# A change to a kernel

A Trainium2 kernel in Tile for eight cores. Each change is traced through the code before it is run; then its result is given, and at the end why.

## The inputs

From the reference program:

~~~python
D_MODEL = 2048
BATCH = 1
SEQ = 512
DEPTH = 1
ATTN_HEADS = 8
ATTN_QK_DIM = 64
ATTN_V_DIM = 2 * ATTN_QK_DIM
ATTN_QK_WIDTH = ATTN_HEADS * 2 * ATTN_QK_DIM
ATTN_WIDTH = ATTN_HEADS * ATTN_V_DIM
Q_BLOCK = 128
MLSTM_HEADS = 4
MLSTM_QK_DIM = 128
MLSTM_V_DIM = 256
MLSTM_QK_WIDTH = MLSTM_HEADS * MLSTM_QK_DIM
MLSTM_WIDTH = MLSTM_HEADS * MLSTM_V_DIM
CONV_WIDTH = 4
CHUNK = 64
N_MEM = 256
CROSS_HEADS = 4
CROSS_HEAD_DIM = 128
CROSS_WIDTH = CROSS_HEADS * CROSS_HEAD_DIM
D_FF = 4 * D_MODEL
EPS = 1e-6
IN_WIDTHS = (ATTN_QK_WIDTH, ATTN_QK_WIDTH, ATTN_WIDTH, 2 * MLSTM_QK_WIDTH, MLSTM_WIDTH, MLSTM_WIDTH, MLSTM_HEADS, MLSTM_HEADS, D_MODEL, D_MODEL)
IN_WIDTH = sum(IN_WIDTHS)
kernel_name = "hybrid_diffattn_mlstm_gated_block"
_drawn_inputs = setup_float32
def setup_float32(seed: int = 0) -> dict:
    key = jax.random.key(0)
    ks = iter(jax.random.split(key, 40))
    f32 = jnp.float32
    def normal(shape, scale):
        return jax.random.normal(next(ks), shape, f32) * scale
    def gain(shape):
        return 1.0 + normal(shape, 0.02)
    L = DEPTH
    return {
        "x": normal((BATCH, SEQ, D_MODEL), 1.0),
        "mem": normal((BATCH, N_MEM, D_MODEL), 1.0),
        "norm_mix": gain((L, D_MODEL)),
        "w_in": normal((L, D_MODEL, IN_WIDTH), D_MODEL ** -0.5),
        "b_igate": normal((L, MLSTM_HEADS), 0.1),
        "b_fgate": jnp.broadcast_to(jnp.linspace(3.0, 6.0, MLSTM_HEADS, dtype=f32), (L, MLSTM_HEADS)) + normal((L, MLSTM_HEADS), 0.1),
        "conv_w": normal((L, CONV_WIDTH, 2 * MLSTM_QK_WIDTH), CONV_WIDTH ** -0.5),
        "conv_b": normal((L, 2 * MLSTM_QK_WIDTH), 0.02),
        "lam_q1": normal((L, ATTN_QK_DIM), 0.1),
        "lam_k1": normal((L, ATTN_QK_DIM), 0.1),
        "lam_q2": normal((L, ATTN_QK_DIM), 0.1),
        "lam_k2": normal((L, ATTN_QK_DIM), 0.1),
        "attn_norm": gain((L, ATTN_V_DIM)),
        "mlstm_norm": gain((L, MLSTM_WIDTH)),
        "w_attn_br": normal((L, ATTN_WIDTH, D_MODEL), ATTN_WIDTH ** -0.5),
        "w_mlstm_br": normal((L, MLSTM_WIDTH, D_MODEL), MLSTM_WIDTH ** -0.5),
        "w_out": normal((L, D_MODEL, D_MODEL), D_MODEL ** -0.5),
        "norm_cross": gain((L, D_MODEL)),
        "norm_mem": gain((L, D_MODEL)),
        "w_cq": normal((L, D_MODEL, CROSS_WIDTH), D_MODEL ** -0.5),
        "w_ckv": normal((L, D_MODEL, 2 * CROSS_WIDTH), D_MODEL ** -0.5),
        "w_co": normal((L, CROSS_WIDTH, D_MODEL), CROSS_WIDTH ** -0.5),
        "norm_mlp": gain((L, D_MODEL)),
        "w_up": normal((L, D_MODEL, D_FF), D_MODEL ** -0.5),
        "w_down": normal((L, D_FF, D_MODEL), D_FF ** -0.5),
        "norm_final": gain((D_MODEL,)),
    }
def setup_float32(seed=0):
    import zlib
    import numpy as np
    out = dict(_drawn_inputs(seed))
    spreads = {}
    factors = {'norm_mix': 3.127,
     'b_igate': 64.0,
     'conv_b': 8.0,
     'lam_k1': 8.0,
     'lam_q2': 8.0,
     'attn_norm': 7.312,
     'mlstm_norm': 8.0,
     'norm_cross': 8.0,
     'norm_mem': 8.0,
     'norm_mlp': 9.848,
     'norm_final': 7.45}
    for name, (base, spread) in spreads.items():
        noise = np.random.default_rng([zlib.crc32(name.encode()), seed]).standard_normal(out[name].shape)
        drawn = base * np.exp(spread * noise) if base else spread * noise
        out[name] = __import__('jax').numpy.asarray(drawn.astype(out[name].dtype))
    for name, factor in factors.items():
        out[name] = (out[name] * factor).astype(out[name].dtype)
    return out
def setup_inputs():
    return {k: jnp.asarray(v).astype(jnp.bfloat16) for k, v in setup_float32(0).items()}
~~~

## The kernel

This version passes the check below. Parts that the changes do not touch are left out, as marked.

~~~python
from contextlib import ExitStack, contextmanager
import numpy as np
import concourse.bass as bass
import concourse.tile as tile
from concourse import mybir
F = mybir.ActivationFunctionType
A = mybir.AluOpType
AX = mybir.AxisListType
BF = mybir.dt.bfloat16
FH = mybir.dt.float16
F32 = mybir.dt.float32
D, S, NK = 2048, 512, 16
EPS = 1e-6
ALL8 = ("core_a", "core_b", "hbm")
G8 = [list(range(8))]
NEG = -1.0e30
O_AQ, O_AK, O_AV, O_MQK, O_MV, O_MO, O_MI, O_MF, O_GA, O_GM = 0, 1024, 2048, 3072, 4096, 5120, 6144, 6148, 6152, 8200
def input_shard_spec():
    return {
        "conv_w": (None, None, ALL8),
        "conv_b": (None, ALL8),
        "mlstm_norm": (None, ALL8),
# ... lines 23 to 47 left out
def kernel(tc, ins, outs):
    nc = tc.nc
    V, T, SC, P, SY = nc.vector, nc.tensor, nc.scalar, nc.gpsimd, nc.sync
    out = outs[0]
    nbt, mmt = _tables()
    nb_d = nc.inline_tensor(nbt, name="negbias_tab")
    mm_d = nc.inline_tensor(mmt, name="mmask_tab")
    id_d = nc.inline_tensor(np.eye(128, dtype=np.float32), name="ident_tab")
    pid = SY.partition_id()
    vpid = V.partition_id()
    TB = [("xr", 16384, 0, 27), ("wmqk", 4096, 0, 27), ("wv1", 4352, 0, 33), ("waq", 4096, 0, 37), ("wak", 4096, 0, 42), ("wv2", 8192, 0, 51),
# ... lines 59 to 82 left out
    for nm, b, t0, t1 in sorted(TB, key=lambda e: (e[1] < 500, -e[3], -e[1])):
# ... lines 84 to 92 left out
    PLAN_END = max(q[1] for q in placed)
    with ExitStack() as es:
# ... lines 95 to 98 left out
        PB = {"acc": 2, "sp": 2, "ml": 2, "wt": 1, "po": 1}
        cnt = {}
        def pt_(tag, shape=(128, 512), dt=F32):
            return pp.tile(list(shape), dt, name=tag, tag=tag, bufs=PB[tag])
        def acc(shape=(128, 512), dt=F32):
            return pt_("acc", shape, dt)
        def ct(shape, dt=F32, name="c"):
            return cst.tile(list(shape), dt, name=name)
        def sb(name, shape, dt, slot=None):
            return big.tile(list(shape), dt, name=name, offset=OFF[slot or name][0])
# ... lines 109 to 112 left out
        def fs():
            return rot("fs", 4, [128, 520], F32)
        def ld(t, src):
            return SY.dma_start(out=t, in_=src)
        w_in = ins["w_in"]
        def wslice(off, width):
            return w_in[0, :, bass.ds(pid * width + off, width)].rearrange("(k p) n -> p k n", p=128)
        def ldk(t, src, n):
            st = t.shape[1] // n
            for q in range(n):
                ld(t[:, q * st:(q + 1) * st, :], src[:, q * st:(q + 1) * st, :])
        xr = sb("xr", [128, 4, D], BF)
        xv = ins["x"][0].rearrange("(t p) f -> p t f", p=128)
        identf = ct([128, 128], F32, "identf")
        g4 = ct([32, 128], BF, "g4")
        ld(identf[:], id_d[:, :])
        SC.dma_start(out=xr[:, :, 0:512], in_=xv[:, :, 0:512])
        for i, nm in enumerate(("norm_mix", "norm_mem")):
            ld(g4[16 * i:16 * i + 16, :], ins[nm][0].rearrange("(k p) -> k p", p=128))
        SC.dma_start(out=xr[:, :, 512:1024], in_=xv[:, :, 512:1024])
        ld(xr[:, :, 1024:1536], xv[:, :, 1024:1536])
        SC.dma_start(out=xr[:, :, 1536:2048], in_=xv[:, :, 1536:2048])
        wmqk = sb("wmqk", [128, NK, 128], BF)
        ldk(wmqk, wslice(O_MQK, 128), 2)
        wv1 = sb("wv1", [128, NK, 136], BF)
        for q in range(2):
            ld(wv1[:, 8 * q:8 * q + 8, 0:128], wslice(O_MV, 128)[:, 8 * q:8 * q + 8])
        ld(wv1[:, :, 128:136], w_in[0, :, O_MI:O_MI + 8].rearrange("(k p) n -> p k n", p=128))
        waq = sb("waq", [128, NK, 128], BF)
        ldk(waq, wslice(O_AQ, 128), 2)
        wak = sb("wak", [128, NK, 128], BF)
        ldk(wak, wslice(O_AK, 128), 2)
        wv2 = sb("wv2", [128, NK, 256], BF)
        for q in range(2):
            for c0, off in ((0, O_AV), (128, O_MO)):
                ld(wv2[:, 8 * q:8 * q + 8, c0:c0 + 128], wslice(off, 128)[:, 8 * q:8 * q + 8])
        negb = sb("negb", [128, 512], F32)
        ld(negb[:], nb_d[bass.ds(pid, 1), :, :].rearrange("o p f -> (o p) f"))
        cw = ct([128, 4], BF, "cw")
        P.dma_start(out=cw[:], in_=ins["conv_w"][0].rearrange("j c -> c j"))
        colsb = ct([128, 4], BF, "colsb")
        P.dma_start(out=colsb[:, 0:1], in_=ins["conv_b"][0].rearrange("(c o) -> c o", o=1))
        P.dma_start(out=colsb[:, 1:2], in_=ins["mlstm_norm"][0].rearrange("(c o) -> c o", o=1))
        P.dma_start(out=colsb[:, 2:3], in_=ins["attn_norm"][0].rearrange("(c o) -> c o", o=1))
        gate_b = ct([128, 2], BF, "gate_b")
        P.dma_start(out=gate_b[:, 0:1], in_=ins["b_igate"][0].partition_broadcast(128))
        P.dma_start(out=gate_b[:, 1:2], in_=ins["b_fgate"][0].partition_broadcast(128))
        lamv = sb("lamv", [128, 4, 64], BF)
        for i, nm in enumerate(("lam_q1", "lam_k1", "lam_q2", "lam_k2")):
            P.dma_start(out=lamv[:, i, :], in_=ins[nm][0].partition_broadcast(128))
        mmask = sb("mmask", [128, 128], F32)
        P.dma_start(out=mmask[:], in_=mm_d[:, :])
        gmlp_b = ct([128, 4], BF, "gmlp_b")
        P.dma_start(out=gmlp_b[:, 0:2], in_=ins["norm_mlp"][0].rearrange("(j p) -> p j", p=128))
        P.dma_start(out=gmlp_b[:, 2:4], in_=ins["norm_cross"][0].rearrange("(j p) -> p j", p=128))
        gfin = ct([128, 256], BF, "gfin")
        P.dma_start(out=gfin[:], in_=ins["norm_final"][0:256].partition_broadcast(128))
        wga = sb("wga", [128, NK, 256], BF)
        ldk(wga, wslice(O_GA, 256), 4)
        wgm = sb("wgm", [128, NK, 256], BF)
        ldk(wgm, wslice(O_GM, 256), 4)
        xo = sb("xo", [128, 4, 256], BF)
        ld(xo[:], ins["x"][0, :, bass.ds(pid * 256, 256)].rearrange("(t p) f -> p t f", p=128))
        mbuf = sb("memb", [128, 4, D], BF)
        memr = mbuf[:, 0:2, :]
        memT = mbuf[:, 2:4, :].bitcast(FH).rearrange("p a (b c) -> p (a b) c", c=256)
        mv_ = ins["mem"][0].rearrange("(t p) f -> p t f", p=128)
        for q in range(4):
            ld(memr[:, :, 512 * q:512 * q + 512], mv_[:, :, 512 * q:512 * q + 512])
        wckv = sb("wckv", [128, NK, 128], BF)
        ldk(wckv, ins["w_ckv"][0].rearrange("(k p) n -> p k n", p=128), 4)
        wab = sb("wab", [128, 8, 256], BF)
        ldk(wab, ins["w_attn_br"][0].rearrange("(k p) n -> p k n", p=128), 2)
        wmb = sb("wmb", [128, 8, 256], BF)
        ldk(wmb, ins["w_mlstm_br"][0].rearrange("(k p) n -> p k n", p=128), 2)
        wout = sb("wout", [128, NK, 256], BF)
        ldk(wout, ins["w_out"][0].rearrange("(k p) n -> p k n", p=128), 8)
        wcq = sb("wcq", [128, 2, 512], BF)
        ld(wcq[:], ins["w_cq"][0].rearrange("(k p) n -> p k n", p=128))
        wco = ct([128, 4, 256], BF, "wco")
        ld(wco[:], ins["w_co"][0].rearrange("(k p) n -> p k n", p=128))
        identb = ct([128, 128], BF, "identb")
        V.tensor_copy(identb[:], identf[:])
        identh = ct([128, 128], FH, "identh")
        V.tensor_copy(identh[:], identf[:])
        onesb = ct([128, 128], BF, "onesb")
        V.memset(onesb[:], 1.0)
# ... lines 200 to 203 left out
        ET = mybir.EngineType
        start_es = ExitStack()
        start_es.enter_context(tc.manual_schedule(engines={ET.DVE, ET.Activation}))
        def rsq(ss, n, inv, name):
            m = ct([128, n], F32, name + "_m")
            V.tensor_scalar(out=m[:], in0=ss, scalar1=inv, scalar2=EPS, op0=A.mult, op1=A.add)
            r = ct([128, n], F32, name)
            P.tensor_tensor(out=r[:], in0=m[:], in1=mhalf[:, 0:n], op=A.pow)
            return r
        def rsq_g(ss, n, inv, name):
            m = ct([128, n], F32, name + "_m")
            yield DV(n)
            V.tensor_scalar(out=m[:], in0=ss, scalar1=inv, scalar2=EPS, op0=A.mult, op1=A.add)
            r = ct([128, n], F32, name)
            yield PW
# ... lines 219 to 223 left out
        V.tensor_copy(gT[:], gp[:])
        xT = sb("xT", [128, NK, 512], FH)
        ss16 = ct([128, 4, 4], F32, "ss16")
        rots = ["acc", "sp", "ml"]
        warm = ct([128, 1], F32, "warm")
        SC.activation(out=warm[:], in_=mhalf[:, 0:1], func=F.Copy)
        def squares(q):
            for t in range(4):
                src = xr[:, t, q * 512:(q + 1) * 512]
                o = ss16[:, t, q:q + 1]
                j = fs()[:].bitcast(BF)[:, 0:512]
                if t < 2:
                    SC.activation(out=j, in_=src, func=F.Square, accum_out=o)
                else:
                    V.scalar_tensor_tensor(out=j, in0=src, scalar=1.0, in1=src, op0=A.mult, op1=A.mult, accum_out=o)
        for q in range(4):
            for k in range(4 * q, 4 * q + 4):
                tp = pt_(rots[k % 3], (128, 512), BF)
# ... lines 242 to 250 left out
        ssx = ct([128, 4], F32, "ssx")
        V.tensor_reduce(out=ssx[:], in_=ss16[:], axis=AX.X, op=A.add)
        rx = rsq(ssx[:], 4, 1.0 / D, "rx")
        rxh = ct([128, 4], F32, "rxh")
        V.tensor_scalar_mul(out=rxh[:], in0=rx[:], scalar1=0.5)
        def bcast_cols(cols, n, tag):
            pb = pt_(tag, (128, 128 * n))
            for t in range(n):
                T.matmul(pb[:, t * 128:(t + 1) * 128], lhsT=cols[:, t:t + 1].to_broadcast([128, 128]), rhs=identf[:], start=True, stop=True)
            return pb
        Rx = sb("Rx", [128, 512], F32)
        pb = bcast_cols(rx, 4, "wt")
        V.tensor_copy(Rx[:], pb[:])
        cols = ct([128, 4], F32, "cols")
        V.tensor_copy(cols[:, 0:3], colsb[:, 0:3])
        cwf = ct([128, 4], F32, "cwf")
        V.tensor_copy(cwf[:], cw[:])
        gbf = ct([128, 2], F32, "gbf")
        V.tensor_copy(gbf[:], gate_b[:])
        gml = ct([128, 1], F32, "gml")
        V.tensor_scalar_mul(out=gml[:], in0=cols[:, 1:2], scalar1=0.5)
        gat = ct([128, 1], F32, "gat")
        V.tensor_scalar_mul(out=gat[:], in0=cols[:, 2:3], scalar1=0.8)
        tri = sb("tri", [128, 128], F32)
        V.tensor_scalar(out=tri[:], in0=mmask[:], scalar1=0.0, scalar2=None, op0=A.is_le)
        lt = sb("lt", [128, 2, 64], F32)
        ls = ct([128, 2], F32, "ls")
        V.tensor_mul(lt[:, 0, :], lamv[:, 0, :], lamv[:, 1, :])
        V.tensor_mul(lt[:, 1, :], lamv[:, 2, :], lamv[:, 3, :])
        V.tensor_reduce(out=ls[:], in_=lt[:], axis=AX.X, op=A.add)
        le = ct([128, 2], F32, "le")
        SC.activation(out=le[:], in_=ls[:], func=F.Exp)
        nlam = ct([128, 1], F32, "nlam")
        V.tensor_sub(nlam[:], le[:, 1:2], le[:, 0:1])
        V.tensor_scalar_add(out=nlam[:], in0=nlam[:], scalar1=-0.2)
        gmlp = ct([128, 4], F32, "gmlp")
        V.tensor_copy(gmlp[:], gmlp_b[:])
        cds = []
        for j in range(4):
            cd = sb(f"cd4{j}", [128, 128], FH)
            V.tensor_scalar_mul(out=cd[:], in0=identh[:], scalar1=cwf[:, j:j + 1])
            cds.append(cd)
        hcb = ct([128, 1], F32, "hcb")
        V.tensor_scalar_mul(out=hcb[:], in0=cols[:, 0:1], scalar1=0.5)
        start_es.close()
        es.enter_context(tc.manual_schedule(engines={ET.Pool, ET.PE, ET.DVE, ET.Activation}))
        class Plan:
            def __init__(self, clock):
                self.free = dict(clock)
                self.ev, self.slots, self.th, self.end = {}, {}, [], 0.0
            def add(self, prio, gen, ready=0.0):
                t = {"g": gen, "r": ready, "p": prio, "q": None}
                self._next(t)
                self.th.append(t)
            def _next(self, t):
                t["q"] = next(t["g"], None)
            def sig(self, key, delay=0.0):
                self.ev[key] = self.end + 0.1 + delay
            def rel(self, tag):
                self.slots[tag].append(self.end + 0.1)
            def run_until(self, keys):
                while not keys or not all(k in self.ev for k in keys):
                    for t in self.th:
                        while t["q"] is not None and t["q"][0] == "W" and t["q"][1] in self.ev:
                            t["r"] = max(t["r"], self.ev[t["q"][1]])
                            self._next(t)
                    self.th = [t for t in self.th if t["q"] is not None]
                    c = []
                    for n, t in enumerate(self.th):
                        kind, what = t["q"][:2]
                        if kind == "E":
                            c.append((max(t["r"], self.free[what]), 1, t["p"], n, t))
                        elif kind == "A" and self.slots[what]:
                            c.append((max(t["r"], min(self.slots[what])), 0, t["p"], n, t))
                    if not c:
                        assert not keys and not self.th, (keys, [(t["p"], t["q"]) for t in self.th])
                        break
                    s0, kind, _, _, t0 = min(c)
                    if kind == 0:
                        tag = t0["q"][1]
                        self.slots[tag].remove(min(self.slots[tag]))
                        t0["r"] = s0
                        self._next(t0)
                        continue
                    e = t0["q"][1]
                    s0, _, _, _, t0 = min((x for x in c if x[1] and x[4]["q"][1] == e and x[0] <= s0 + 0.2), key=lambda x: (x[2], x[0], x[3]))
                    self.end = s0 + t0["q"][2]
                    self.free[e] = self.end
                    t0["r"] = self.end + 0.1
                    self._next(t0)
        S_ = Plan({"PE": 22.0, "DVE": 27.0, "ACT": 26.5, "POOL": 28.0})
        S_.slots = {"acc": [0.0] * 2, "sp": [0.0] * 2, "ml": [0.0] * 2, "wt": [0.0], "po": [0.0], "pd": [0.0] * 4, "ya": [0.0]}
        S_.ev = {"rx": 28.0, "Rx": 30.5, "x": 22.0}
        sig, rel = S_.sig, S_.rel
        def W(key):
            return ("W", key)
        def Q(tag):
            return ("A", tag)
        def PE(c):
            return ("E", "PE", c)
        def mm(n, cnt=1):
            return PE(cnt * max(0.03, n * 0.000513))
        def DV(n, k=0.00104):
            return ("E", "DVE", 0.07 + n * k)
        def AC(n):
            return ("E", "ACT", 0.1 + n * 0.0009)
        PO, PW = ("E", "POOL", 0.1), ("E", "POOL", 1.0)
        def X(mb, q=1.5):
            return 0.9 + mb * 2.9 + q
        AG = "R p f -> S p R f"
# ... lines 361 to 363 left out
        def exchange(dests):
            with tc.collective(replica_groups=G8, shared_outs=[d[:] for d in dests], sems=len(dests)) as cc:
                for d, s in zip(dests, cc.sems):
                    sem_of[id(d)] = s
                def send(dst, src, pat=AG, kind="repeat"):
                    sm = sem_of[id(dst)]
                    inc = cc.remote_dma_broadcast_einops(dst[:], src, remote_sem=sm, **{kind: pat})
                    cc.wait_inc(sm, inc, acquire=[dst[:]])
                yield send
        def gemm_g(ps, wt, c0, n0=0, n=512):
            for k0 in range(0, NK, 4):
                yield mm(n, 4)
                for k in range(k0, k0 + 4):
                    T.matmul(ps[:], lhsT=wt[:, k, c0:c0 + 128], rhs=xT[:, k, n0:n0 + n], start=(k == 0), stop=(k == NK - 1))
        def gemm_t(ps, wt, t, n):
            for k0 in range(0, NK, 4):
                yield mm(n, 4)
                for k in range(k0, k0 + 4):
                    T.matmul(ps[:], lhsT=xT[:, k, t * 128:(t + 1) * 128], rhs=wt[:, k, :], start=(k == 0), stop=(k == NK - 1))
        def bcast_g(cols, n, pb):
            yield PE(0.27 * n)
            for t in range(n):
                T.matmul(pb[:, t * 128:(t + 1) * 128], lhsT=cols[:, t:t + 1].to_broadcast([128, 128]), rhs=identf[:], start=True, stop=True)
        qkA = sb("qkA", [128, 8, 512], FH)
        attA = sb("attA", [128, 8, 512], FH)
# ... lines 389 to 399 left out
        hf = sb("hf", [128, 4, 128], FH)
        attf = sb("attf", [128, 512], F32)
        sqa = sb("sqa", [128, 512], BF)
        xoT = ct([128, 2, 512], BF, "xoT")
        tgs, yA, s1A, cqA, coA, x2A = {}, {}, {}, {}, {}, {}
        snd = {}
        def conv_g():
            yield Q("acc")
            ps = acc()
            yield W("x")
            yield from gemm_g(ps, wmqk, 0)
            sig("mqk_gemm")
            yield W("Rx")
            u = sb("u", [128, 528], FH)
            yield DV(512)
            V.memset(u[:, 0:3], 0.0)
            V.tensor_mul(u[:, 3:515], ps[:], Rx[:])
            rel("acc")
            yield Q("ml")
            pcv = pt_("ml")
            yield mm(512, 4)
            for j in range(4):
                T.matmul(pcv[:], lhsT=cds[j][:], rhs=u[:, j:j + 512], start=(j == 0), stop=(j == 3))
            th = fs()[:].bitcast(FH)[:, 0:512]
            yield AC(512)
            SC.activation(out=th, in_=pcv[:], func=F.Tanh, scale=0.5, bias=hcb[:])
            yield DV(128)
            V.tensor_scalar_add(out=th, in0=th, scalar1=1.0)
            mqk = sb("mqk", [128, 512], FH)
            yield DV(570)
            V.scalar_tensor_tensor(out=mqk[:], in0=pcv[:], scalar=cols[:, 0:1], in1=th, op0=A.add, op1=A.mult)
            rel("ml")
            yield PO
            snd[0](qkA, mqk[:])
            sig("qk", X(1, 5))
        def v1_g():
            yield W("mqk_gemm")
            yield W("v1go")
            for t in range(4):
                yield Q("acc")
                pv = acc((128, 136))
                yield from gemm_t(pv, wv1, t, 136)
                yield W("rx")
                yield DV(60)
                V.tensor_scalar_mul(out=gz[:, t, :], in0=pv[:, 128:136], scalar1=rx[:, t:t + 1])
                yield AC(160)
                if t == 0:
                    P.memset(vm1[:, :, 128:129], 1.0)
                SC.activation(out=vm1[:, t, 0:128], in_=pv[:, 0:128], func=F.Copy, scale=rx[:, t:t + 1])
                rel("acc")
            sig("vm1")
            gif = ct([128, 2, 4], F32, "gif")
            yield DV(190)
            for i in range(2):
                V.tensor_scalar_add(out=gif[:, i, :].unsqueeze(2), in0=gz[:, :, bass.ds(vpid // 2 + 4 * i, 1)], scalar1=gbf[:, i:i + 1])
            la = ct([128, 4], F32, "la")
            yield AC(1900)
            SC.activation(out=la[:], in_=gif[:, 1, :], func=F.Abs)
            SC.activation(out=la[:], in_=la[:], func=F.Exp, scale=-1.0)
            SC.activation(out=la[:], in_=la[:], func=F.Ln, bias=1.0)
            lf = ct([128, 4], F32, "lf")
            lx = ct([128, 4], F32, "lx")
            yield DV(190)
            V.scalar_tensor_tensor(out=lf[:], in0=gif[:, 1, :], scalar=0.0, in1=la[:], op0=A.min, op1=A.subtract)
            V.memset(lx[:, 0:1], 0.0)
            V.tensor_tensor_scan(out=lx[:, 1:4], data0=onesf[:, 0:3], data1=lf[:, 0:3], initial=0.0, op0=A.mult, op1=A.add)
            yield Q("ml")
            pB = pt_("ml", (128, 4))
            yield PE(0.3)
            T.matmul(pB[:], lhsT=tri[:], rhs=lf[:], start=True, stop=False)
            T.matmul(pB[:], lhsT=onesf[:], rhs=lx[:], start=False, stop=True)
            Bc = ct([128, 4], F32, "Bc")
            yield DV(190)
            V.tensor_copy(Bc[:], pB[:])
            V.tensor_sub(acol[:], gif[:, 0, :], Bc[:])
            rel("ml")
            yield Q("ml")
            pb = pt_("ml")
            yield from bcast_g(acol, 4, pb)
            yield DV(1024)
            V.tensor_tensor_scan(out=Mx[:], data0=pb[:], data1=mhalf[:, 0:1].to_broadcast([128, 512]), initial=0.0, op0=A.max, op1=A.max)
            rel("ml")
            sig("Mx")
            yield Q("ml")
            pM = pt_("ml", (128, 4))
            yield PE(0.9)
            for t in range(4):
                T.matmul(pM[:, t:t + 1], lhsT=Mx[0:1, 128 * t:128 * t + 128], rhs=onesf[0:1, 0:1], start=True, stop=True)
            yield DV(20)
            V.tensor_add(Em[:], Bc[:], pM[:])
            rel("ml")
            yield AC(20)
            SC.activation(out=Em[:], in_=Em[:], func=F.Exp, scale=-1.0)
            sig("Em")
        ees = []
        def mE_g():
            yield W("Mx")
            for t in range(4):
                c0 = 128 * t
                n = 512 - c0
                md = rot("Md", 2, [128, 128], F32)
                yield DV(128)
                V.tensor_add(md[:], Mx[:, c0:c0 + 128], mmask[:])
                ee = rot("ee", 4, [128, 512], F32)
                if n > 128:
                    yield AC(n - 128)
                    SC.activation(out=ee[:, 128:n], in_=Mx[:, c0 + 128:512], func=F.Exp, scale=-1.0, bias=acol[:, t:t + 1])
                yield AC(200)
                SC.activation(out=ee[:, 0:128], in_=md[:], func=F.Exp, scale=-1.0, bias=acol[:, t:t + 1])
                ees.append(ee)
                sig(f"ee{t}")
        def mlstm_g():
            yield W("qk")
            pts = []
            for t in range(4):
                c0 = 128 * t
                n = 512 - c0
                yield W(f"ee{t}")
                yield Q("ml")
                qp = pt_("ml")
                yield mm(n)
                T.matmul(qp[:, 0:n], lhsT=qkA[:, bass.ds(tpid // 2 + 4, 1), c0:c0 + 128].rearrange("p o f -> p (o f)"),
                         rhs=qkA[:, bass.ds(tpid // 2, 1), c0:512].rearrange("p o f -> p (o f)"), start=True, stop=True)
                pt = rot("pt", 4, [128, 512], FH)
                yield DV(n)
                V.scalar_tensor_tensor(out=pt[:, 0:n], in0=qp[:, 0:n], scalar=0.25 * 128.0 ** -0.5, in1=ees[t][:, 0:n], op0=A.mult, op1=A.mult)
                rel("ml")
                pts.append(pt)
            yield W("vm1")
            yield W("Em")
            yield Q("ml")
            yield Q("ml")
            pn = [pt_("ml", (128, 2, 129)) for _ in range(2)]
            yield mm(129, 10)
            for jt in range(4):
                for t in range(jt + 1):
                    T.matmul(pn[jt // 2][:, jt % 2, :], lhsT=pts[t][:, (jt - t) * 128:(jt - t + 1) * 128], rhs=vm1[:, t, :], start=(t == 0), stop=(t == jt))
            rden = ct([128, 4], F32, "rden")
            yield AC(60)
            for h in range(2):
                SC.activation(out=rden[:, 2 * h:2 * h + 2].unsqueeze(2), in_=pn[h][:, :, 128:129], func=F.Abs)
            yield DV(190)
            V.tensor_max(rden[:], rden[:], Em[:])
            V.reciprocal(rden[:], rden[:])
            ssm = ct([128, 4], F32, "ssm")
            yield AC(1400)
            for jt in range(4):
                jm = rot("jm", 2, [128, 128], F32)
                SC.activation(out=jm[:], in_=pn[jt // 2][:, jt % 2, 0:128], func=F.Square, scale=rden[:, jt:jt + 1], accum_out=ssm[:, jt:jt + 1])
            yield PO
            snd[0](ssA, ssm[:])
            sig("ss", X(0.02, 4))
            yield DV(800)
            for jt in range(4):
                V.tensor_scalar_mul(out=hf[:, jt, :], in0=pn[jt // 2][:, jt % 2, 0:128], scalar1=rden[:, jt:jt + 1])
            rel("ml")
            rel("ml")
            sig("hf")
        def hm_g():
            yield W("hf")
            yield W("tho")
            hg = sb("hg", [128, 4, 128], FH)
            yield DV(500, 0.0008)
            V.tensor_mul(hg[:], hf[:], tho[:])
            yield W("ss")
            ssp = ct([128, 4], F32, "ssp")
            yield DV(20)
            V.tensor_reduce(out=ssp[:], in_=ssA[:, bass.ds((vpid // 2) * 2, 2), :].rearrange("p a b -> p b a"), axis=AX.X, op=A.add)
            rm = yield from rsq_g(ssp[:], 4, 1.0 / 256, "rm")
            yield Q("ml")
            tp = pt_("ml", (128, 512), FH)
            for jt in range(4):
                yield DV(30)
                V.tensor_scalar_mul(out=hg[:, jt, :], in0=hg[:, jt, :], scalar1=rm[:, jt:jt + 1])
            yield mm(128, 4)
            for jt in range(4):
                T.transpose(tp[:, 128 * jt:128 * jt + 128], hg[:, jt, :], identh[:])
            hmT = sb("hmT", [128, 512], FH)
            yield DV(330)
            V.tensor_scalar_mul(out=hmT[:], in0=tp[:], scalar1=gml[:])
            rel("ml")
            yield PO
            snd[0](hmA, hmT[:])
            sig("hm", X(1, 2))
        def aqk_g():
            yield W("mqk_gemm")
            for wt, dst, key in ((waq, qT, "q"), (wak, kT, "k")):
                yield W(f"a{key}go")
                yield Q("acc")
                ps = acc()
                yield from gemm_g(ps, wt, 0)
                yield W("Rx")
                yield DV(512)
                if key == "q":
                    V.scalar_tensor_tensor(out=qT[:], in0=ps[:], scalar=-0.125, in1=Rx[:], op0=A.mult, op1=A.mult)
                else:
                    V.tensor_mul(kT[:], ps[:], Rx[:])
                rel("acc")
                sig(key)
        def v2_g():
            yield W("v2go")
            for t in range(4):
                yield Q("acc")
                pv = acc((128, 256))
                yield from gemm_t(pv, wv2, t, 256)
                yield AC(180)
                SC.activation(out=va[:, t, :], in_=pv[:, 0:128], func=F.Copy, scale=rx[:, t:t + 1])
                yield AC(180)
                SC.activation(out=tho[:, t, :], in_=pv[:, 128:256], func=F.Tanh, scale=rxh[:, t:t + 1])
                rel("acc")
                sig(f"va{t}")
                yield DV(30)
                V.tensor_scalar_add(out=tho[:, t, :], in0=tho[:, t, :], scalar1=1.0)
            sig("tho")
        aw = {}
        def attS_g(m):
            yield W("q")
            yield W("k")
            for i in (3, 2, 1, 0):
                n = 128 * (i + 1)
                yield Q("pd")
                yield Q("sp")
                sp = pt_("sp")
                yield PE(n * 0.00075)
                T.matmul(sp[:, 0:n], lhsT=qT[64 * m:64 * m + 64, 128 * i:128 * i + 128], rhs=kT[64 * m:64 * m + 64, 0:n], start=True, stop=True)
                sbt = fs()
                mn = cst.tile([128, 1], F32, name="mn", tag="mn", bufs=4)
                yield DV(n)
                V.tensor_tensor_reduce(out=sbt[:, 0:n], in0=sp[:, 0:n], in1=negb[:, 512 - n:512], scale=1.0, scalar=3.0e38, op0=A.add, op1=A.min, accum_out=mn[:])
                rel("sp")
                pe = rot("pe", 4, [128, 512], FH)
                l = cst.tile([128, 1], F32, name="l", tag="l", bufs=4)
                yield AC(n + 180)
                SC.activation(out=pe[:, 0:n], in_=sbt[:, 0:n], func=F.Exp, scale=-1.0, bias=mn[:], accum_out=l[:])
                ri = cst.tile([128, 1], F32, name="ri", tag="ri", bufs=4)
                dd = rot("dd", 4, [128, 128], FH)
                yield DV(260)
                V.reciprocal(ri[:], l[:])
                if m == 0:
                    V.tensor_scalar_mul(out=dd[:], in0=identh[:], scalar1=ri[:])
                else:
                    V.tensor_scalar(out=dd[:], in0=identh[:], scalar1=ri[:], scalar2=nlam[:], op0=A.mult, op1=A.mult)
                aw[i, m] = (pe, dd)
                sig(f"aw{i}{m}")
        def attW_g():
            yield Q("po")
            po = pt_("po")
            for i in (3, 2, 1, 0):
                n = 128 * (i + 1)
                yield W(f"aw{i}0")
                yield W(f"aw{i}1")
                yield Q("wt")
                wtp = pt_("wt")
                yield mm(128, 2 * i + 2)
                for b in range(i + 1):
                    for m in range(2):
                        T.matmul(wtp[:, b * 128:(b + 1) * 128], lhsT=aw[i, m][0][:, b * 128:(b + 1) * 128], rhs=aw[i, m][1][:], start=(m == 0), stop=(m == 1))
                rel("pd")
                rel("pd")
                wT = rot("wT", 2, [128, 512], FH)
                yield AC(n)
                SC.activation(out=wT[:, 0:n], in_=wtp[:, 0:n], func=F.Copy)
                rel("wt")
                sl = slice(128 * i, 128 * i + 128)
                for b in range(i + 1):
                    yield W(f"va{b}")
                yield mm(128, i + 1)
                for b in range(i + 1):
                    T.matmul(po[:, sl], lhsT=va[:, b, :], rhs=wT[:, b * 128:(b + 1) * 128], start=(b == 0), stop=(b == i))
                sig(f"pv{i}")
                yield AC(70)
                SC.activation(out=sqa[:, sl], in_=po[:, sl], func=F.Square)
                yield DV(128)
                V.tensor_copy(attf[:, sl], po[:, sl])
            rel("po")
            yield Q("sp")
            pss = pt_("sp", (128, 4))
            yield PE(0.1)
            for t in range(4):
                T.matmul(pss[:, t:t + 1], lhsT=sqa[:, 128 * t:128 * t + 128], rhs=onesb[:, 0:1], start=True, stop=True)
            ra = yield from rsq_g(pss[:], 4, 1.0 / 128, "ra")
            rel("sp")
            yield Q("sp")
            pb = pt_("sp")
            yield from bcast_g(ra, 4, pb)
            attT = sb("attT", [128, 512], FH)
            yield DV(560)
            V.scalar_tensor_tensor(out=attT[:], in0=pb[:], scalar=gat[:], in1=attf[:], op0=A.mult, op1=A.mult)
            rel("sp")
            yield PO
            snd[0](attA, attT[:])
            sig("att", X(1, 2))
        mss = ct([128, 2, 2], F32, "mss")
        def memsq_g():
# ... lines 694 to 726 left out
            sig("ck", X(0.5, 2))
        def memT_g(par):
            yield W("memgo")
            for k in range(par, NK, 2):
                yield Q("ml")
                tp = pt_("ml", (128, 256), BF)
                yield mm(128, 2)
                for t in range(2):
                    T.transpose(tp[:, t * 128:(t + 1) * 128], memr[:, t, k * 128:(k + 1) * 128], identb[:])
                if par:
                    yield DV(190)
                    V.tensor_scalar_mul(out=memT[:, k, :], in0=tp[:], scalar1=gT[:, 16 + k:17 + k])
                else:
                    yield AC(280)
                    SC.activation(out=memT[:, k, :], in_=tp[:], func=F.Copy, scale=gT[:, 16 + k:17 + k])
                rel("ml")
                sig(f"mt{k}")
        wcqh = wcq[:].bitcast(FH)
        def xo_g():
            yield W("xogo")
            for j in range(2):
                yield Q("ml")
                tp = pt_("ml", (128, 512), BF)
                yield mm(128, 4)
                for t in range(4):
                    T.transpose(tp[:, t * 128:(t + 1) * 128], xo[:, t, j * 128:(j + 1) * 128], identb[:])
                yield DV(256)
                V.tensor_copy(xoT[:, j, :], tp[:])
                rel("ml")
            yield W("wcqgo")
            for k in range(2):
                yield DV(190)
                V.tensor_scalar_mul(out=wcqh[:, k, :], in0=wcq[:, k, :], scalar1=gmlp[:, 2 + k:3 + k])
            sig("xo")
        cv = [None]
        def cv_g():
            yield W("ck")
            cv[0] = sb("cv", [128, 2, 4, 128], FH)
            for mt in range(2):
# ... lines 766 to 768 left out
                for g in range(4):
                    T.transpose(tp[:, g * 128:(g + 1) * 128], ckA[:, 4 + g, mt * 128:(mt + 1) * 128], identh[:])
                yield AC(420)
                SC.activation(out=cv[0][:, mt].rearrange("p a b -> p (a b)"), in_=tp[:], func=F.Copy)
                rel("ml")
            sig("cv")
        def gates_g(h):
            yield W(f"g{h}go")
            for gi, wt in enumerate((wga, wgm)):
                for j in range(2):
                    yield Q("acc")
# ... lines 780 to 1024 left out
        def s2_g():
# ... lines 1026 to 1028 left out
            pss = pt_("ml", (128, 4))
            yield PE(0.2)
            for t in range(4):
                for j in range(2):
# ... lines 1033 to 1036 left out
            rel("ml")
            yield PO
            snd[2](s2A, s2[:])
            sig("s2", X(0.02, 5))
            yield W("up1")
            for t in range(4):
                yield Q("ml")
                tp = pt_("ml", (128, 256))
                yield PE(0.5)
                for j in range(2):
                    T.transpose(tp[:, j * 128:(j + 1) * 128], x1[:, j, t * 128:(t + 1) * 128], identf[:])
                yield DV(256)
                V.tensor_copy(x2t[:, t, :], tp[:])
                rel("ml")
            s2t = ct([128, 4], F32, "s2t")
            yield DV(200)
            V.tensor_reduce(out=s2t[:], in_=s2A[:].rearrange("p a b -> p b a"), axis=AX.X, op=A.add)
            V.tensor_scalar(out=r2[:], in0=s2t[:], scalar1=1.0 / D, scalar2=EPS, op0=A.mult, op1=A.add)
            V.reciprocal(r2[:], r2[:])
        for key, at in (("v1go", 25.5), ("aqgo", 29.0), ("akgo", 32.0), ("v2go", 38.0), ("g0go", 45.5), ("g1go", 45.5), ("xogo", 46.0), ("memgo", 49.5),
                        ("ckvgo", 52.5), ("wcqgo", 62.5), ("wabgo", 54.0), ("wmbgo", 55.6), ("woutgo", 61.6), ("y1go", 0.0)):
            S_.ev[key] = at
        with exchange([qkA, ssA, attA, hmA]) as send:
            snd[0] = send
            S_.add(0, conv_g())
            S_.add(1, v1_g())
            S_.add(2, mE_g())
            S_.add(2, mlstm_g())
            S_.add(2, hm_g())
            S_.add(5, attS_g(0))
            S_.add(5, attS_g(1))
            S_.add(4, attW_g())
            S_.add(10, aqk_g())
            S_.add(11, v2_g())
            S_.add(12, xo_g())
            S_.add(13, memT_g(0))
            S_.add(13, memT_g(1))
            S_.add(13, memsq_g())
            S_.add(12, gates_g(0))
            S_.run_until(("att", "hm"))
        wup = [None, None]
        wuv = ins["w_up"][0].rearrange("(k p) n -> p k n", p=128)
        def ld_wup(q):
            wup[q] = sb(f"wup{q}", [128, NK, 512], BF)
            ldk(wup[q], wuv[:, :, 512 * q:512 * q + 512], 16)
        ckA = sb("ckA", [128, 8, 256], FH)
        dests = [ckA]
# ... lines 1084 to 1150 left out
~~~

## The check

Each version is built for the chip and then run in the instruction-level simulator with its race detector on. The run must end, and the outputs must be finite and agree with the reference within bounds. A version can fail by a data race, a semaphore race, a deadlock, NaN or inf, wrong values, a read of memory that it has not written, or a refusal by the build. The simulator fills memory that was never written with NaN and refuses most reads of bytes that still belong to an earlier tile. Tile gives a tile its slot at its first write; tiles of one tag take their slots in the order in which the code first writes them, while other ready work may be reordered; a deadlock over slots is found when the kernel is built. The race detector takes semaphore waits and drains, with what follows from them, as order. Queue order serves between TensorE's matmuls and transposes, except in the row-tile case below; on another engine it does not order a compute instruction's write after an earlier compute instruction's read, whatever the distance. It also counts as data races, when nothing orders them, two engines on one PSUM bank and 32-partition quadrant, reads included; two matmuls from different row tiles of one tiling mode into one bank and quadrant; and two Pool instructions in which different Q7 cores both read or both write the same 16 partitions, the cores being counted from each operand's start partition. A wait on an engine's compute instruction covers its earlier compute instructions. Most reads of SBUF or PSUM bytes last written under another tensor's name are refused, padding included.

## Change 1, to the kernel above

~~~diff
--- before.py
+++ after.py
@@ -133,44 +133,47 @@
         ld(xr[:, :, 1024:1536], xv[:, :, 1024:1536])
         SC.dma_start(out=xr[:, :, 1536:2048], in_=xv[:, :, 1536:2048])
         wmqk = sb("wmqk", [128, NK, 128], BF)
-        ldk(wmqk, wslice(O_MQK, 128), 2)
         wv1 = sb("wv1", [128, NK, 136], BF)
-        for q in range(2):
-            ld(wv1[:, 8 * q:8 * q + 8, 0:128], wslice(O_MV, 128)[:, 8 * q:8 * q + 8])
-        ld(wv1[:, :, 128:136], w_in[0, :, O_MI:O_MI + 8].rearrange("(k p) n -> p k n", p=128))
         waq = sb("waq", [128, NK, 128], BF)
-        ldk(waq, wslice(O_AQ, 128), 2)
         wak = sb("wak", [128, NK, 128], BF)
-        ldk(wak, wslice(O_AK, 128), 2)
         wv2 = sb("wv2", [128, NK, 256], BF)
-        for q in range(2):
+        negb = sb("negb", [128, 512], F32)
+        cw = ct([128, 4], BF, "cw")
+        colsb = ct([128, 4], BF, "colsb")
+        gate_b = ct([128, 2], BF, "gate_b")
+        lamv = sb("lamv", [128, 4, 64], BF)
+        mmask = sb("mmask", [128, 128], F32)
+        gmlp_b = ct([128, 4], BF, "gmlp_b")
+        gfin = ct([128, 256], BF, "gfin")
+        smalls = [(cw[:], ins["conv_w"][0].rearrange("j c -> c j")),
+                  (colsb[:, 0:1], ins["conv_b"][0].rearrange("(c o) -> c o", o=1)),
+                  (gate_b[:, 0:1], ins["b_igate"][0].partition_broadcast(128)),
+                  (gate_b[:, 1:2], ins["b_fgate"][0].partition_broadcast(128)),
+                  (mmask[:], mm_d[:, :]),
+                  (colsb[:, 1:2], ins["mlstm_norm"][0].rearrange("(c o) -> c o", o=1)),
+                  (colsb[:, 2:3], ins["attn_norm"][0].rearrange("(c o) -> c o", o=1)),
+                  *[(lamv[:, i, :], ins[nm][0].partition_broadcast(128)) for i, nm in enumerate(("lam_q1", "lam_k1", "lam_q2", "lam_k2"))],
+                  (gmlp_b[:, 0:2], ins["norm_mlp"][0].rearrange("(j p) -> p j", p=128)),
+                  (gmlp_b[:, 2:4], ins["norm_cross"][0].rearrange("(j p) -> p j", p=128)),
+                  (gfin[:], ins["norm_final"][0:256].partition_broadcast(128))]
+        def ldi(t, src):
+            ld(t, src)
+            if smalls:
+                ld(*smalls.pop(0))
+        for t, off, w0, w1 in ((wmqk, O_MQK, 0, 128), (wv1, O_MV, 0, 128), (wv1, O_MI, 128, 136), (waq, O_AQ, 0, 128), (wak, O_AK, 0, 128)):
+            if w0:
+                ld(t[:, :, w0:w1], w_in[0, :, off:off + 8].rearrange("(k p) n -> p k n", p=128))
+                continue
+            for q in range(2):
+                ldi(t[:, 8 * q:8 * q + 8, w0:w1], wslice(off, 128)[:, 8 * q:8 * q + 8])
+        ld(negb[:], nb_d[bass.ds(pid, 1), :, :].rearrange("o p f -> (o p) f"))
+        for q in range(4):
             for c0, off in ((0, O_AV), (128, O_MO)):
-                ld(wv2[:, 8 * q:8 * q + 8, c0:c0 + 128], wslice(off, 128)[:, 8 * q:8 * q + 8])
-        negb = sb("negb", [128, 512], F32)
-        ld(negb[:], nb_d[bass.ds(pid, 1), :, :].rearrange("o p f -> (o p) f"))
-        cw = ct([128, 4], BF, "cw")
-        P.dma_start(out=cw[:], in_=ins["conv_w"][0].rearrange("j c -> c j"))
-        colsb = ct([128, 4], BF, "colsb")
-        P.dma_start(out=colsb[:, 0:1], in_=ins["conv_b"][0].rearrange("(c o) -> c o", o=1))
-        P.dma_start(out=colsb[:, 1:2], in_=ins["mlstm_norm"][0].rearrange("(c o) -> c o", o=1))
-        P.dma_start(out=colsb[:, 2:3], in_=ins["attn_norm"][0].rearrange("(c o) -> c o", o=1))
-        gate_b = ct([128, 2], BF, "gate_b")
-        P.dma_start(out=gate_b[:, 0:1], in_=ins["b_igate"][0].partition_broadcast(128))
-        P.dma_start(out=gate_b[:, 1:2], in_=ins["b_fgate"][0].partition_broadcast(128))
-        lamv = sb("lamv", [128, 4, 64], BF)
-        for i, nm in enumerate(("lam_q1", "lam_k1", "lam_q2", "lam_k2")):
-            P.dma_start(out=lamv[:, i, :], in_=ins[nm][0].partition_broadcast(128))
-        mmask = sb("mmask", [128, 128], F32)
-        P.dma_start(out=mmask[:], in_=mm_d[:, :])
-        gmlp_b = ct([128, 4], BF, "gmlp_b")
-        P.dma_start(out=gmlp_b[:, 0:2], in_=ins["norm_mlp"][0].rearrange("(j p) -> p j", p=128))
-        P.dma_start(out=gmlp_b[:, 2:4], in_=ins["norm_cross"][0].rearrange("(j p) -> p j", p=128))
-        gfin = ct([128, 256], BF, "gfin")
-        P.dma_start(out=gfin[:], in_=ins["norm_final"][0:256].partition_broadcast(128))
+                ldi(wv2[:, 4 * q:4 * q + 4, c0:c0 + 128], wslice(off, 128)[:, 4 * q:4 * q + 4])
         wga = sb("wga", [128, NK, 256], BF)
-        ldk(wga, wslice(O_GA, 256), 4)
+        ldk(wga, wslice(O_GA, 256), 8)
         wgm = sb("wgm", [128, NK, 256], BF)
-        ldk(wgm, wslice(O_GM, 256), 4)
+        ldk(wgm, wslice(O_GM, 256), 8)
         xo = sb("xo", [128, 4, 256], BF)
         ld(xo[:], ins["x"][0, :, bass.ds(pid * 256, 256)].rearrange("(t p) f -> p t f", p=128))
         mbuf = sb("memb", [128, 4, D], BF)
@@ -227,12 +230,15 @@
         rots = ["acc", "sp", "ml"]
         warm = ct([128, 1], F32, "warm")
         SC.activation(out=warm[:], in_=mhalf[:, 0:1], func=F.Copy)
+        jP = ct([128, 512], BF, "jP")
         def squares(q):
             for t in range(4):
                 src = xr[:, t, q * 512:(q + 1) * 512]
                 o = ss16[:, t, q:q + 1]
                 j = fs()[:].bitcast(BF)[:, 0:512]
-                if t < 2:
+                if t == 3:
+                    P.scalar_tensor_tensor(out=jP[:], in0=src, scalar=1.0, in1=src, op0=A.mult, op1=A.mult, accum_out=o)
+                elif t == 0 or (t == 1 and q % 2):
                     SC.activation(out=j, in_=src, func=F.Square, accum_out=o)
                 else:
                     V.scalar_tensor_tensor(out=j, in0=src, scalar=1.0, in1=src, op0=A.mult, op1=A.mult, accum_out=o)
@@ -262,36 +268,18 @@
         pb = bcast_cols(rx, 4, "wt")
         V.tensor_copy(Rx[:], pb[:])
         cols = ct([128, 4], F32, "cols")
-        V.tensor_copy(cols[:, 0:3], colsb[:, 0:3])
         cwf = ct([128, 4], F32, "cwf")
-        V.tensor_copy(cwf[:], cw[:])
         gbf = ct([128, 2], F32, "gbf")
-        V.tensor_copy(gbf[:], gate_b[:])
         gml = ct([128, 1], F32, "gml")
-        V.tensor_scalar_mul(out=gml[:], in0=cols[:, 1:2], scalar1=0.5)
         gat = ct([128, 1], F32, "gat")
-        V.tensor_scalar_mul(out=gat[:], in0=cols[:, 2:3], scalar1=0.8)
         tri = sb("tri", [128, 128], F32)
-        V.tensor_scalar(out=tri[:], in0=mmask[:], scalar1=0.0, scalar2=None, op0=A.is_le)
         lt = sb("lt", [128, 2, 64], F32)
         ls = ct([128, 2], F32, "ls")
-        V.tensor_mul(lt[:, 0, :], lamv[:, 0, :], lamv[:, 1, :])
-        V.tensor_mul(lt[:, 1, :], lamv[:, 2, :], lamv[:, 3, :])
-        V.tensor_reduce(out=ls[:], in_=lt[:], axis=AX.X, op=A.add)
         le = ct([128, 2], F32, "le")
-        SC.activation(out=le[:], in_=ls[:], func=F.Exp)
         nlam = ct([128, 1], F32, "nlam")
-        V.tensor_sub(nlam[:], le[:, 1:2], le[:, 0:1])
-        V.tensor_scalar_add(out=nlam[:], in0=nlam[:], scalar1=-0.2)
         gmlp = ct([128, 4], F32, "gmlp")
-        V.tensor_copy(gmlp[:], gmlp_b[:])
-        cds = []
-        for j in range(4):
-            cd = sb(f"cd4{j}", [128, 128], FH)
-            V.tensor_scalar_mul(out=cd[:], in0=identh[:], scalar1=cwf[:, j:j + 1])
-            cds.append(cd)
+        cds = [sb(f"cd4{j}", [128, 128], FH) for j in range(4)]
         hcb = ct([128, 1], F32, "hcb")
-        V.tensor_scalar_mul(out=hcb[:], in0=cols[:, 0:1], scalar1=0.5)
         start_es.close()
         es.enter_context(tc.manual_schedule(engines={ET.Pool, ET.PE, ET.DVE, ET.Activation}))
         class Plan:
@@ -305,9 +293,9 @@
             def _next(self, t):
                 t["q"] = next(t["g"], None)
             def sig(self, key, delay=0.0):
-                self.ev[key] = self.end + 0.1 + delay
+                self.ev[key] = self.end + self.lag + delay
             def rel(self, tag):
-                self.slots[tag].append(self.end + 0.1)
+                self.slots[tag].append(self.end + self.lag)
             def run_until(self, keys):
                 while not keys or not all(k in self.ev for k in keys):
                     for t in self.th:
@@ -336,11 +324,15 @@
                     s0, _, _, _, t0 = min((x for x in c if x[1] and x[4]["q"][1] == e and x[0] <= s0 + 0.2), key=lambda x: (x[2], x[0], x[3]))
                     self.end = s0 + t0["q"][2]
                     self.free[e] = self.end
-                    t0["r"] = self.end + 0.1
+                    lag = {"PE": 0.25, "DVE": 0.13, "ACT": 0.2, "POOL": 0.15}[e]
+                    t0["r"] = self.end
+                    self.lag = lag
                     self._next(t0)
-        S_ = Plan({"PE": 22.0, "DVE": 27.0, "ACT": 26.5, "POOL": 28.0})
+                    if t0["q"] is not None and (t0["q"][0] != "E" or t0["q"][1] != e or e != "PE"):
+                        t0["r"] += lag
+        S_ = Plan({"PE": 22.0, "DVE": 27.0, "ACT": 25.0, "POOL": 22.0})
         S_.slots = {"acc": [0.0] * 2, "sp": [0.0] * 2, "ml": [0.0] * 2, "wt": [0.0], "po": [0.0], "pd": [0.0] * 4, "ya": [0.0]}
-        S_.ev = {"rx": 28.0, "Rx": 30.5, "x": 22.0}
+        S_.ev = {"rx": 27.0, "Rx": 29.0, "x": 22.0}
         sig, rel = S_.sig, S_.rel
         def W(key):
             return ("W", key)
@@ -403,6 +395,46 @@
         xoT = ct([128, 2, 512], BF, "xoT")
         tgs, yA, s1A, cqA, coA, x2A = {}, {}, {}, {}, {}, {}
         snd = {}
+        def par_g():
+            yield W("par1")
+            yield PO
+            P.tensor_copy(cwf[:], cw[:])
+            for j in range(4):
+                yield PO
+                P.tensor_scalar_mul(out=cds[j][:], in0=identh[:], scalar1=cwf[:, j:j + 1])
+            yield PO
+            P.tensor_copy(cols[:, 0:1], colsb[:, 0:1])
+            yield PO
+            P.tensor_scalar_mul(out=hcb[:], in0=cols[:, 0:1], scalar1=0.5)
+            yield PO
+            P.tensor_copy(gbf[:], gate_b[:])
+            sig("par")
+            yield W("par2")
+            yield PO
+            P.tensor_scalar(out=tri[:], in0=mmask[:], scalar1=0.0, scalar2=None, op0=A.is_le)
+            sig("tri")
+            yield PO
+            P.tensor_copy(cols[:, 1:3], colsb[:, 1:3])
+            yield PO
+            P.tensor_scalar_mul(out=gml[:], in0=cols[:, 1:2], scalar1=0.5)
+            yield PO
+            P.tensor_scalar_mul(out=gat[:], in0=cols[:, 2:3], scalar1=0.8)
+            yield W("par3")
+            for i in range(2):
+                yield PO
+                P.tensor_mul(lt[:, i, :], lamv[:, 2 * i, :], lamv[:, 2 * i + 1, :])
+            yield DV(128)
+            V.tensor_reduce(out=ls[:], in_=lt[:], axis=AX.X, op=A.add)
+            yield AC(2)
+            SC.activation(out=le[:], in_=ls[:], func=F.Exp)
+            yield PO
+            P.tensor_sub(nlam[:], le[:, 1:2], le[:, 0:1])
+            yield PO
+            P.tensor_scalar_add(out=nlam[:], in0=nlam[:], scalar1=-0.2)
+            sig("lam")
+            yield PO
+            P.tensor_copy(gmlp[:], gmlp_b[:])
+            sig("gmlp")
         def conv_g():
             yield Q("acc")
             ps = acc()
@@ -410,6 +442,7 @@
             yield from gemm_g(ps, wmqk, 0)
             sig("mqk_gemm")
             yield W("Rx")
+            yield W("par")
             u = sb("u", [128, 528], FH)
             yield DV(512)
             V.memset(u[:, 0:3], 0.0)
@@ -436,8 +469,8 @@
             yield W("mqk_gemm")
             yield W("v1go")
             for t in range(4):
-                yield Q("acc")
-                pv = acc((128, 136))
+                yield Q("sp")
+                pv = pt_("sp", (128, 136))
                 yield from gemm_t(pv, wv1, t, 136)
                 yield W("rx")
                 yield DV(60)
@@ -446,7 +479,7 @@
                 if t == 0:
                     P.memset(vm1[:, :, 128:129], 1.0)
                 SC.activation(out=vm1[:, t, 0:128], in_=pv[:, 0:128], func=F.Copy, scale=rx[:, t:t + 1])
-                rel("acc")
+                rel("sp")
             sig("vm1")
             gif = ct([128, 2, 4], F32, "gif")
             yield DV(190)
@@ -463,6 +496,7 @@
             V.scalar_tensor_tensor(out=lf[:], in0=gif[:, 1, :], scalar=0.0, in1=la[:], op0=A.min, op1=A.subtract)
             V.memset(lx[:, 0:1], 0.0)
             V.tensor_tensor_scan(out=lx[:, 1:4], data0=onesf[:, 0:3], data1=lf[:, 0:3], initial=0.0, op0=A.mult, op1=A.add)
+            yield W("tri")
             yield Q("ml")
             pB = pt_("ml", (128, 4))
             yield PE(0.3)
@@ -615,6 +649,7 @@
         def attS_g(m):
             yield W("q")
             yield W("k")
+            yield W("lam")
             for i in (3, 2, 1, 0):
                 n = 128 * (i + 1)
                 yield Q("pd")
@@ -754,6 +789,7 @@
                 V.tensor_copy(xoT[:, j, :], tp[:])
                 rel("ml")
             yield W("wcqgo")
+            yield W("gmlp")
             for k in range(2):
                 yield DV(190)
                 V.tensor_scalar_mul(out=wcqh[:, k, :], in0=wcq[:, k, :], scalar1=gmlp[:, 2 + k:3 + k])
@@ -1053,21 +1089,22 @@
             V.tensor_reduce(out=s2t[:], in_=s2A[:].rearrange("p a b -> p b a"), axis=AX.X, op=A.add)
             V.tensor_scalar(out=r2[:], in0=s2t[:], scalar1=1.0 / D, scalar2=EPS, op0=A.mult, op1=A.add)
             V.reciprocal(r2[:], r2[:])
-        for key, at in (("v1go", 25.5), ("aqgo", 29.0), ("akgo", 32.0), ("v2go", 38.0), ("g0go", 45.5), ("g1go", 45.5), ("xogo", 46.0), ("memgo", 49.5),
+        for key, at in (("par1", 20.0), ("par2", 26.0), ("par3", 32.0), ("v1go", 25.5), ("aqgo", 29.0), ("akgo", 32.0), ("v2go", 38.0), ("g0go", 45.5), ("g1go", 45.5), ("xogo", 46.0), ("memgo", 49.5),
                         ("ckvgo", 52.5), ("wcqgo", 62.5), ("wabgo", 54.0), ("wmbgo", 55.6), ("woutgo", 61.6), ("y1go", 0.0)):
             S_.ev[key] = at
         with exchange([qkA, ssA, attA, hmA]) as send:
             snd[0] = send
+            S_.add(0, par_g())
             S_.add(0, conv_g())
             S_.add(1, v1_g())
             S_.add(2, mE_g())
             S_.add(2, mlstm_g())
             S_.add(2, hm_g())
-            S_.add(5, attS_g(0))
-            S_.add(5, attS_g(1))
-            S_.add(4, attW_g())
-            S_.add(10, aqk_g())
-            S_.add(11, v2_g())
+            S_.add(3, attS_g(0))
+            S_.add(3, attS_g(1))
+            S_.add(2.5, attW_g())
+            S_.add(4, aqk_g())
+            S_.add(5, v2_g())
             S_.add(12, xo_g())
             S_.add(13, memT_g(0))
             S_.add(13, memT_g(1))
~~~

### Trace

1. Hunks in order.
 - Loads: small parameter loads move from `P.dma_start` to `ld` on SY through a `smalls` list; `wv2` goes in four k-groups; `wga`/`wgm` in eight pieces.
 - `squares`: t=3 moves to Pool with a new `jP` [128,512] BF; ACT takes t=0 and, for odd q, t=1.
 - Start block: the casts and products for `cols`, `cwf`, `gbf`, `gml`, `gat`, `tri`, `lt`, `nlam`, `gmlp`, `cds`, `hcb` are removed; the tiles stay.
 - `Plan`: a per-engine `lag`; start clocks and the `rx`/`Rx` times change.
 - New `par_g` writes the removed values, mostly on Pool.
 - `conv_g` waits "par"; `v1_g` takes tag "sp" and waits "tri"; `attS_g` waits "lam"; `xo_g` waits "gmlp".
 - New event times and thread priorities.

2. Are all small loads issued? `smalls` holds cw 1, conv_b 1, gates 2, mmask 1, norms 2, lam 4, gmlp 2, gfin 1: 14 entries. `ldi` runs twice for each of `wmqk`, `wv1`, `waq` and `wak`, which is 8 pops, then 4×2=8 for `wv2`: 16 chances. The list empties on the sixth `wv2` load, and `if smalls:` covers the last two.

3. Weight coverage. For `wv1`, (O_MV,0,128) gives k 0:8 and 8:16 into columns 0:128. The row (O_MI,128,136) takes the `if w0` branch and fills 128:136 from `off:off+8`. The last `wv2` trip, q=3, writes k 12:16 in both column halves; the middle trip q=1 writes 4:8. `ldk(...,8)` gives st=16//8=2. Every element is written once.

4. Are these loads legal on SY? The Trainium skill (DMA: Bandwidth & Descriptors) restricts casts and accumulating DMAs to the GpSimd path. The bf16 inputs go to BF tiles. `mmask` is F32; the dtype of `mm_d` comes from `_tables`, which is left out. The short two-byte runs of `cw` number 512, far below 65,535 per engine.

5. Squares on Pool. `P.scalar_tensor_tensor(out=jP[:], in0=src, ..., accum_out=o)` reads `xr` in SBUF and writes `jP` and `ss16[:, 3, q:q+1]`, both SBUF, so Pool's lack of a PSUM port is not met. `jP` is written for q=0,1,2,3; each write starts at partition 0, so core k always owns the same 16 partitions. Nobody reads `jP`. Is an accumulator output legal on this engine? The Trainium skill does not say; the printed lines do not decide it, and a build refusal stays possible.

6. Is `ss16` complete? For q=0: t=0 ACT, t=1 and t=2 DVE, t=3 Pool. For q=1: t=0 and 1 ACT, t=2 DVE, t=3 Pool. q=2 repeats q=0, q=3 repeats q=1. All 16 columns are written before `V.tensor_reduce(out=ssx...)` in code order, and the dependency across engines is tracked. For t=3 the call `fs()` makes a tile that is not written; a slot comes at first write, so it takes none by that rule. `rot` is left out.

7. `self.lag` is not set in `__init__`. Can `sig` or `rel` run first? The printed generators begin with a `yield`, and the first `sig` of `par_g` and of `conv_g` follows an "E" step. That step sets `self.lag = lag` before `self._next(t0)`. The printed lines therefore never meet it unset; `memsq_g` and `gates_g` are partly left out.

8. Who writes `cwf`, `cds`, `hcb`, `gbf` before use? `par_g` passes "par1" at 20.0; Pool's clock starts at 22.0. Its eight PO steps (cwf, four cds, cols, hcb, gbf) advance by 0.1+0.15 each, so "par" is near 24. `conv_g` has `yield W("par")` before `hcb` and `cds` are used. `v1_g` reads `gbf` without that wait. It starts after "mqk_gemm", which follows 16×0.263=4.2 from PE's 22.0, near 26.2; then come four more gemms, "rx" at 27.0, DVE and ACT steps. The plan emits by earliest start, so the `gbf` write is emitted earlier and the true dependency is tracked.

9. `tri`, `gml`, `gat`: after "par2" at 26.0, `tri` is emitted and `v1_g` has `yield W("tri")` ahead of its matmul. `cols[:, 1:3]`, `gml` and `gat` follow before 27.5. `hm_g` reads `gml` after the "ss" exchange; `attW_g` reads `gat` after `aw`, thus after "lam", and `par_g` emits `gat` before `sig("lam")`. `cols[:, 0:1]` was copied before "par", as `conv_g` needs.

10. `nlam`, `gmlp`: "par3" is 32.0. `P.tensor_mul` fills `lt[:, 0]` from `lamv` 0 and 1 and `lt[:, 1]` from 2 and 3; then the DVE reduce, ACT Exp, Pool subtract and -0.2. The m=1 branch reads `nlam` after `yield W("lam")`. `xo_g` waits "gmlp" before slicing 2:4. Other readers of `gmlp[:, 0:2]` lie in left-out lines.

11. New Pool operands: `identh` FH, `cwf` F32 columns, `mmask`, `lamv` and `lt` are all SBUF and start at partition 0. Consecutive Pool instructions use matching partitions, so the skill's warning about Pool instructions not being a barrier between Q7 cores does not create a cross-core read here.

12. Tag "sp" has two banks, and `v1_g` now draws from them. Each trip does Q("sp"), a gemm, a DVE read, an ACT read, `rel("sp")`; both readers are emitted before the release. `v1_g` holds one slot and asks for no second, so attS cannot be locked out for ever. DVE's `pv[:, 128:136]` read and ACT's `pv[:, 0:128]` read share a bank: does something order them? Same-bank accesses by two engines on one tensor are serialised by Tile.

13. The "pd" chain: four slots, each attS thread takes one per block, attW returns two. Could attS(0) take all four? Both become ready at the same event and have priority 3; grants at equal time alternate by thread, so attS(1) takes its first "pd" before attS(0) asks again. By then `v1_g` has normally left "sp", since it has priority 1 against 4 for the q/k gemms.

14. Buffer plan: `lamv` and `lt` now live to about 33 and `cds` are written earlier, with the `TB` rows for them left out. Whether a later tile shares those bytes cannot be read off; no finding. `jP` adds 1 KiB per partition to `cst`; the total cannot be formed.

15. Forecast: no printed line yields a missing writer, race or cycle. The riskiest new access is `v1_g`'s read of `gbf`, closed by the Pool start at 22.0 against "mqk_gemm" near 26.2. The residual doubt is the Pool accumulator output and the unseen byte plan. The version is expected to pass.

Verdict before the run: it passes the check (chance of passing: 64 in 100).

### Result

The version was refused by the build.

~~~text
ValueError: I-289: Engine Pool is invalid for TensorScalarPtr instruction. Must be DVE. A scalar_tensor_tensor runs only on the Vector engine (DVE), and the compiler refuses the program. Use nc.vector.scalar_tensor_tensor
~~~

## Trying a fix

The message refuses a TensorScalarPtr instruction on Pool and names `scalar_tensor_tensor`, which only the Vector engine runs. One printed line asks Pool for it: in `squares`, the branch `if t == 3:` that the change added, `P.scalar_tensor_tensor(out=jP[:], ...)`, issued once for each of the four values of q. Step 5 of the trace doubted only its accumulator output; the operation itself is refused. A repair that keeps the squaring on Pool has still to fill `ss16[:, 3, q:q+1]`. `P.tensor_tensor` already runs on Pool in `rsq`, so it can form the product in `jP`; the sum along the free dimension then goes to the `V.tensor_reduce` used below for `ssx`. The other new Pool calls are `tensor_copy`, `tensor_scalar`, `tensor_scalar_mul`, `tensor_scalar_add`, `tensor_mul` and `tensor_sub`; none is a `scalar_tensor_tensor`, so they stay.

~~~diff
--- before.py
+++ after.py
@@ -238,5 +238,6 @@
                 j = fs()[:].bitcast(BF)[:, 0:512]
                 if t == 3:
-                    P.scalar_tensor_tensor(out=jP[:], in0=src, scalar=1.0, in1=src, op0=A.mult, op1=A.mult, accum_out=o)
+                    P.tensor_tensor(out=jP[:], in0=src, in1=src, op=A.mult)
+                    V.tensor_reduce(out=o, in_=jP[:], axis=AX.X, op=A.add)
                 elif t == 0 or (t == 1 and q % 2):
                     SC.activation(out=j, in_=src, func=F.Square, accum_out=o)
~~~

Pool now runs a plain product and DVE the sum, so the refused instruction is gone. Tile orders the reduce after the product and the next product after that reduce. No tile is added. Squares are rounded to bf16 before the sum, a small error that averages out over 2048 terms. The remaining risks are a second refusal of a Pool call in `par_g`, where `cds` takes a column scalar, and the unseen byte plan for `lamv`, `lt` and `cds`. Chance of passing: 66 in 100.

The patched version passed the check.

The run confirms the cause: with the two new lines the build accepts the kernel and the check passes, though the patched version was not run on a chip. It also clears the other Pool calls of `par_g`, including `cds` with its column scalar. The patch cures the fault. It gives up the single fused instruction: DVE takes back the summing for `t == 3`, and the one `jP` makes each product wait for the previous reduce. Sending `t == 3` to the `V.scalar_tensor_tensor` branch would also mend it, but would take the squaring off Pool.

## Why change 1 failed

The rule that decides the case comes from the message: a `scalar_tensor_tensor` is legal on the Vector engine alone, whatever its operands or its place in the schedule. Before the change, `squares` issued it on `V` for `t >= 2` and used ACT for the rest, and that choice of engine was all that protected these lines.

On a chip. The build refuses this version, so no program exists and nothing reaches a chip.

The trace in hindsight. Step 5 had the right line but asked only about the accumulator output. That `scalar_tensor_tensor` itself exists on Pool was assumed. The printed code hinted otherwise: the kernel before the change issues it only as `V.scalar_tensor_tensor`, while its printed Pool compute is `P.tensor_tensor` and `P.memset`. That is a hint; the rule itself is in the message. Step 15 kept the doubt, yet ranked it below a pass and named `gbf` as the riskiest access.

Smaller points. Step 13's "grants at equal time alternate by thread" is false: `run_until` takes the smallest of time, kind, priority and thread number, so `attS_g(0)` can take its "pd" and also its "sp" before `attS_g(1)` takes "pd". The conclusion there still holds, because `attS_g(0)` must pass a PE step before it asks for "pd" again, and a grant at an equal time goes ahead of that step. Step 13's "normally left" is no proof; what bears on it is the absence of a second slot held by `v1_g`, from step 12. The byte plan that step 14 left open raised no objection in the run of the patched version, which keeps `jP`, the later uses of `lamv` and `lt`, and the moved writes of `cds`.

To carry over. When a change moves an instruction from one engine to another, check that the operation itself is allowed there, not only its operands' memory and partitions: a `scalar_tensor_tensor` runs only on the Vector engine.
